# A change to a kernel

A Trainium2 kernel in Tile for eight cores. Each change is traced through the code before it is run; then its result is given, and at the end why.

## The inputs

From the reference program:

~~~python
D_MODEL = 1024
BATCH = 1
SEQ = 256
DEPTH = 2
MEM_LEN = 256
SSM_WIDTH = D_MODEL // 2
SSM_GROUP = 16
SSM_GROUPS = SSM_WIDTH // SSM_GROUP
SSM_STATE = 64
DIFF_WIDTH = D_MODEL - SSM_WIDTH
DIFF_HEADS = 4
DIFF_V_DIM = DIFF_WIDTH // DIFF_HEADS
DIFF_QK_DIM = DIFF_V_DIM // 2
MIX_WIDTH = SSM_WIDTH + DIFF_WIDTH
IN_PROJ_WIDTH = SSM_WIDTH + 3 * DIFF_WIDTH
XATTN_HEADS = 4
XATTN_HEAD_DIM = D_MODEL // XATTN_HEADS
D_FF = ((8 * D_MODEL // 3 + 127) // 128) * 128
NUM_BUCKETS = 32
MAX_DISTANCE = 128
Q_BLOCK = 128
EPS = 1e-6
kernel_name = "hybrid_s5_diffattn_macaron_decoder"
~~~

The reference program's inputs, by name, type and shape, before any split over the cores:

~~~text
x: bfloat16 [1, 256, 1024]
mem: bfloat16 [1, 256, 1024]
rel_bias: bfloat16 [32, 4]
ffn1_norm: bfloat16 [2, 1024]
ffn1_w_gate: bfloat16 [2, 1024, 2816]
ffn1_w_up: bfloat16 [2, 1024, 2816]
ffn1_w_down: bfloat16 [2, 2816, 1024]
mix_norm: bfloat16 [2, 1024]
w_in: bfloat16 [2, 1024, 2048]
ssm_lambda_re: bfloat16 [2, 32, 64]
ssm_lambda_im: bfloat16 [2, 32, 64]
ssm_b_re: bfloat16 [2, 32, 64, 16]
ssm_b_im: bfloat16 [2, 32, 64, 16]
ssm_c_re: bfloat16 [2, 32, 16, 64]
ssm_c_im: bfloat16 [2, 32, 16, 64]
ssm_d: bfloat16 [2, 32, 16]
ssm_log_dt: bfloat16 [2, 32]
ssm_w_glu: bfloat16 [2, 512, 1024]
ssm_b_glu: bfloat16 [2, 1024]
ssm_out_norm: bfloat16 [2, 512]
diff_lambda_q1: bfloat16 [2, 64]
diff_lambda_k1: bfloat16 [2, 64]
diff_lambda_q2: bfloat16 [2, 64]
diff_lambda_k2: bfloat16 [2, 64]
diff_subln: bfloat16 [2, 128]
w_out: bfloat16 [2, 1024, 1024]
xattn_norm: bfloat16 [2, 1024]
mem_norm: bfloat16 [2, 1024]
xattn_wq: bfloat16 [2, 1024, 1024]
xattn_wkv: bfloat16 [2, 1024, 2048]
xattn_wo: bfloat16 [2, 1024, 1024]
ffn2_norm: bfloat16 [2, 1024]
ffn2_w_gate: bfloat16 [2, 1024, 2816]
ffn2_w_up: bfloat16 [2, 1024, 2816]
ffn2_w_down: bfloat16 [2, 2816, 1024]
final_norm: bfloat16 [1024]
~~~

## The kernel

This version passes the check below. Parts that the changes do not touch are left out, as marked.

~~~python
import math
import ml_dtypes
import numpy as np
import concourse.bass as bass
from concourse import mybir
BF = mybir.dt.bfloat16
F16 = mybir.dt.float16
F32 = mybir.dt.float32
F32R = mybir.dt.float32r
ALU = mybir.AluOpType
ACT = mybir.ActivationFunctionType
AX = mybir.AxisListType
ALL8 = ("core_a", "core_b", "hbm")
Q4 = ("core_a", "core_b")
G8 = [list(range(8))]
L = 2
D = 1024
S = 256
F8 = 352
CH = ((0, 128), (128, 128), (256, 96))
EPS = 1e-6
MAGIC = 1.5 * 2.0**23
TURN = 6.283185
TWO = {"h", "hg", "sg", "g", "t", "xx", "hs", "ss", "e1", "full", "wide", "rB"}
# ... lines 25 to 64 left out
class K:
    def __init__(self, tc, ins, outs):
        self.tc = tc
        self.nc = tc.nc
        self.ins = ins
        self.out = outs[0]
    def mm(self, out, lhsT, rhs, start=True, stop=True, **kw):
        return self.nc.tensor.matmul(out, lhsT, rhs, start=start, stop=stop, **kw)
    def after(self, ins, name, reason):
        self.tc.add_manual_dep(
            ins,
            name,
            mybir.DependencyInfo(mybir.DependencyClass.Sync, mybir.DependencyReason.DATA),
            reason=reason,
        )
    def dma(self, out, in_):
        d = self.nc.sync.dma_start(out=out, in_=in_)
        if self.gate_ins is not None:
            self.after(d.ins, self.gate_ins, "keep the weight stream behind the exchange")
            self.gate_ins = None
        if self.window:
            if len(self.flight) >= self.window:
                self.after(d.ins, self.flight[-self.window], "few weight DMAs in flight")
            self.flight.append(d.ins.name)
        return d
    def gate(self, name, window=0):
        self.gate_ins = name
        self.window = window
        self.flight = []
    def warm(self, n):
        p = self.ps([128, 512], tag="B")
        for _ in range(n):
            self.mm(p[:], self.onesb[:], self.zeros[:])
    def ps(self, shape, dt=F32, tag="A"):
        return self.psum.tile(shape, dt, name=f"ps{tag}", tag=tag)
    def sb(self, shape, dt, tag, bufs=None):
        if bufs is None:
            bufs = 2 if tag in TWO else 1
        return self.work.tile(shape, dt, name=tag, tag=tag, bufs=bufs)
    def gather(self, items):
        tc = self.tc
        with tc.collective(replica_groups=G8, shared_outs=[d[:] for d, _ in items], sems=len(items)) as cc:
            incs = []
            for (dst, src), sem in zip(items, cc.sems):
                incs.append(cc.remote_dma_broadcast_einops(dst[:], src[:], remote_sem=sem, repeat="R p f -> S p R f"))
            for (dst, src), sem, inc in zip(items, cc.sems, incs):
                cc.wait_inc(sem, inc, acquire=[dst[:]])
    def resid(self, scale_ident):
        p = self.ps([128, S])
        self.mm(p[:], scale_ident[:], self.h[:], True, False)
        return p
    def send_hs(self, hs, sq):
        nc = self.nc
        p = self.ps([128, 2], tag="S")
        for i in range(2):
            self.mm(p[:, i : i + 1], sq[:, i * 128 : (i + 1) * 128], self.onesb[:, 0:1])
        ss = self.sb([128, 2], F32, "ss")
        nc.vector.tensor_copy(ss[:], p[:])
        hg = self.sb([128, 8, S], F16, "hg")
        sg = self.sb([128, 8, 2], F32, "sg")
        self.gather([(hg, hs), (sg, ss)])
        return hg, sg
    def next_from_psum(self, p, scale, gain):
        nc = self.nc
        hs = self.sb([128, S], F16, "hs")
        nc.vector.tensor_scalar(hs[:], p[:], self.vec16[:, gain : gain + 1], float(scale), ALU.mult, ALU.mult)
        sq = self.sb([128, S], BF, "sq")
        nc.scalar.activation(sq[:], p[:], ACT.Square, scale=float(scale))
        hn = self.sb([128, S], F32, "h")
        nc.vector.tensor_scalar(hn[:], p[:], float(scale), None, ALU.mult)
        self.h = hn
        return self.send_hs(hs, sq)
    def rstd(self, sg, dim, name, sc=16.0):
        nc = self.nc
        tot = self.sb([128, 2], F32, "tot" + name)
        i = nc.vector.tensor_reduce(tot[:], sg[:].rearrange("p r i -> p i r"), AX.X, ALU.add)
        self.landed = i.ins.name
        if self.on_land is not None:
            f, self.on_land = self.on_land, None
            f()
        ms = self.sb([128, 2], F32, "ms" + name)
        nc.vector.tensor_scalar(ms[:], tot[:], 1.0 / (dim * sc * sc), EPS / (sc * sc), ALU.mult, ALU.add)
        r = self.sb([128, 2], F32R, "r" + name)
        nc.gpsimd.tensor_tensor(r[:], ms[:], self.mhalf[:, 0:2], ALU.pow)
        return r
    def bcast(self, r):
        p = self.ps([128, S], tag="S")
        for i in range(2):
            self.mm(p[:, i * 128 : (i + 1) * 128], r[:, i : i + 1].to_broadcast([128, 128]), self.identr[:])
        return p
    def ffn(self, l, w, hg, sg, gain, fill=None, fill2=None, fill_r=None):
        nc = self.nc
        wg, wu, wd = w
        r = self.rstd(sg, D, "n")
        if fill_r is not None:
            fill_r()
        G, U, g, x2 = {}, {}, {}, {}
        acts = [None] * 3
        items = []
        def wcols(t, k, c):
            return t[:, k, c:256:2] if c < 2 else t[:, k, 256:352]
        def mg(c, ks=range(8)):
            cs = CH[c][1]
            if 0 in ks:
                G[c] = self.ps([128, S])
            for k in ks:
                self.mm(G[c][:cs], wcols(wg, k, c), hg[:, k, :], k == 0, k == 7)
        def mu(c, ks=range(8)):
            cs = CH[c][1]
            if 0 in ks:
                U[c] = self.ps([128, S])
            for k in ks:
                self.mm(U[c][:cs], wcols(wu, k, c), hg[:, k, :], k == 0, k == 7)
        def tanh(c, g):
            cs = CH[c][1]
            t = self.sb([128, S], F32, "t")
            nc.scalar.activation(t[:cs], g[:cs], ACT.Tanh, scale=0.5)
            return t
        def gate(c):
            cs = CH[c][1]
            g = self.sb([128, S], F32, "g")
            nc.vector.tensor_tensor(g[:cs], G[c][:cs], rB[:cs], ALU.mult)
            return tanh(c, g)
        def gate_a(c, t):
            cs = CH[c][1]
            xx = self.sb([128, S], F32, "xx")
            nc.vector.scalar_tensor_tensor(xx[:cs], t[:cs], 1.0, G[c][:cs], ALU.add, ALU.mult)
            return xx
        def gate_b(c, xx):
            cs = CH[c][1]
            x2 = self.sb([128, S], F32, "x2")
            nc.vector.tensor_tensor(x2[:cs], xx[:cs], rB2[:cs], ALU.mult)
            return x2
        def act(c, x2):
            cs = CH[c][1]
            a = self.sb([cs, S], F16, f"a{c}")
            nc.vector.tensor_tensor(a[:], x2[:cs], U[c][:cs], ALU.mult)
            ag = self.sb([cs, 8, S], F16, f"ag{c}")
            acts[c] = ag
            items.append((ag, a))
# ... lines 205 to 212 left out
        t0 = tanh(0, g0)
        rB = self.sb([128, S], F32, "rB")
        nc.scalar.copy(rB[:], pB[:])
        mg(1)
        rB2 = self.sb([128, S], F32, "rB2")
        nc.vector.scalar_tensor_tensor(rB2[:], rB[:], 1.0 / 16, rB[:], ALU.mult, ALU.mult)
        xx0 = gate_a(0, t0)
        act(0, gate_b(0, xx0))
        t1 = gate(1)
        mg(2)
        mu(1)
        t2 = gate(2)
        act(1, gate_b(1, gate_a(1, t1)))
        x22 = gate_b(2, gate_a(2, t2))
        mu(2)
        last = gain is None
        if last:
            pd = [self.ps([128, 128]) for a in range(2)]
            for a in range(2):
                self.mm(pd[a][:], self.h[:, a * 128 : (a + 1) * 128], self.identq[:], True, False)
        else:
            pd = self.resid(self.identq)
        act(2, x22)
# ... lines 236 to 239 left out
        for c, (c0, cs) in enumerate(CH):
# ... lines 241 to 256 left out
    def mixer(self, l, w, hg, sg, gain, fill0=None, fill1=None, fill_s=None, fill=None, fill_y=None, fill2=None, fill3=None):
# ... lines 258 to 273 left out
        rB = self.sb([128, S], F32, "rB")
# ... lines 275 to 281 left out
        def rot(j, eng):
            tab = self.tabs[:, 2 * l + j]
            m1 = self.sb([128, 2, S], F16, f"m1{j}")
            eng.tensor_tensor(m1[:], bu[j][:], tab[:, 0:1, :].to_broadcast([128, 2, S]), ALU.mult)
            m2 = self.sb([128, 2, S], F16, f"m2{j}")
            eng.tensor_tensor(m2[:], bu[j][:], tab[:, 1:2, :].to_broadcast([128, 2, S]), ALU.mult)
            return m1, m2
# ... lines 289 to 310 left out
        def wsum(j, m1, m2):
            ww = self.sb([128, 2, S], F16, f"ww{j}")
            nc.vector.tensor_tensor(ww[:, 0, :], m1[:, 0, :], m2[:, 1, :], ALU.add)
            nc.vector.tensor_tensor(ww[:, 1, :], m1[:, 1, :], m2[:, 0, :], ALU.subtract)
            return ww
        def scan(j, ww):
            yy = self.sb([128, 2, S], F16, f"yy{j}")
            for i in range(2):
                nc.vector.tensor_tensor_scan(
                    yy[:, i, :],
                    self.rdec[:, 2 * l + j : 2 * l + j + 1].to_broadcast([128, S]),
                    ww[:, i, :],
                    0.0,
                    ALU.mult,
                    ALU.add,
                )
            return yy
        def back(j, yy, q, eng):
            tab = self.tabs[:, 2 * l + j]
            pp = self.sb([128, 2, S], F16, f"pp{q}{j}")
            eng.tensor_tensor(pp[:], yy[:], tab[:, q : q + 1, :].to_broadcast([128, 2, S]), ALU.mult)
            return pp
# ... lines 333 to 339 left out
        P = self.sb([128, 2, S], F16, "P")
# ... lines 341 to 379 left out
        py = self.ps([128, S])
# ... lines 381 to 396 left out
        on = self.sb([128, 128], F16, "on")
# ... lines 398 to 470 left out
    def xkv_new(self, l):
        kx = self.const.tile([128, 2, S], F16, name=f"kx{l}", tag=f"kx{l}")
        vx = self.const.tile([128, 2, S], F16, name=f"vx{l}", tag=f"vx{l}")
        return kx, vx
    def xkv(self, l, w, kv, pieces):
        nc = self.nc
        wk, wv = w["wk"], w["wv"]
        kx, vx = kv
        mT = self.memT
        for q in pieces:
            t = q % 2
            p = self.ps([128, S], tag="B")
            for k in range(8):
                if q < 2:
                    self.mm(p[:], wk[:, k, t * 128 : (t + 1) * 128], mT[:, k, :], k == 0, k == 7)
                else:
                    self.mm(p[:], mT[:, k, t * 128 : (t + 1) * 128], wv[:, k, :], k == 0, k == 7)
            if q < 2:
                nc.vector.tensor_tensor(kx[:, t, :], p[:], self.rmB[:], ALU.mult)
            else:
                nc.scalar.activation(vx[:, t, :], p[:], ACT.Copy, scale=self.memr[:, t : t + 1].bitcast(F32))
    def xattn(self, l, w, kv, hg, sg, gain, fill=None, fill2=None):
        nc = self.nc
        wq, wo = w["wq"], w["wo"]
        kx, vx = kv
        qo = self.qoff_p
        r = self.rstd(sg, D, "x")
        ro = self.sb([128, 1], F32, "ro")
        nc.vector.tensor_scalar(ro[:], r[:, bass.ds(self.qb_v, 1)].bitcast(F32), 1.0 / 16, None, ALU.mult)
        qx = self.sb([128, 2, 128], F16, "qx")
        for t in range(2):
            p = self.ps([128, 128])
            for k in range(8):
                self.mm(p[:], wq[:, k, t * 128 : (t + 1) * 128], hg[:, k, bass.ds(qo, 128)], k == 0, k == 7)
            if t == 0:
                nc.vector.tensor_copy(qx[:, t, :], p[:])
            else:
                nc.scalar.copy(qx[:, t, :], p[:])
        psc = self.ps([128, S])
        for t in range(2):
            self.mm(psc[:], qx[:, t, :], kx[:, t, :], t == 0, t == 1)
        mx = self.sb([128, 1], F32, "xmx")
        nc.vector.tensor_reduce(mx[:], psc[:], AX.X, ALU.max, negate=True)
        nb = self.sb([128, 1], F32, "xnb")
        nc.vector.tensor_tensor(nb[:], mx[:], ro[:], ALU.mult)
        P = self.sb([128, S], F16, "xP")
        ls = self.sb([128, 1], F32, "xls")
        nc.scalar.activation(P[:], psc[:], ACT.Exp, bias=nb[:], scale=ro[:], accum_out=ls[:])
        pT = self.ps([128, 2, 128], F16, tag="B")
        for kb in range(2):
            nc.tensor.transpose(pT[:, kb, :], P[:, kb * 128 : (kb + 1) * 128], self.identh[:])
        rlr = self.sb([128, 1], F32R, "xrlr")
        with nc.allow_low_precision(reason="fp32r holds the reciprocal for a one-pass broadcast"):
            nc.vector.reciprocal(rlr[:], ls[:])
        PT = self.sb([128, 2, 128], F16, "xPT")
        nc.vector.tensor_copy(PT[:], pT[:])
        pl = self.ps([128, 128], tag="S")
        self.mm(pl[:], rlr[:].to_broadcast([128, 128]), self.identr[:])
        rlB = self.sb([128, 128], F32, "rlB")
        nc.scalar.copy(rlB[:], pl[:])
# ... lines 531 to 555 left out
    def gather_x(self, dst, src):
        tc = self.tc
        d = dst[:].rearrange("p r t q -> p r (t q)")
        with tc.collective(replica_groups=G8, shared_outs=[d], sems=1) as cc:
            inc = cc.remote_dma_broadcast_einops(
                d, src[:].rearrange("p t q -> p (t q)"), remote_sem=cc.sems[0], repeat="R p f -> S p R f"
            )
            cc.wait_inc(cc.sems[0], inc, acquire=[d])
    def load_ffn(self, l, nm):
        for f in self.load_ffn_parts(l, nm):
            f()
        return self.wf
    def load_ffn_parts(self, l, nm):
        ins = self.ins
        wg = self.wts.tile([128, 8, F8], BF, name=f"{nm}g{l}", tag="ffg", bufs=2)
        wu = self.wts.tile([128, 8, F8], BF, name=f"{nm}u{l}", tag="ffu", bufs=2)
        wd = self.wts.tile([128, 8, 2, 128], BF, name=f"{nm}d{l}", tag="ffd", bufs=2)
        wd2 = self.wts.tile([96, 8, 128], BF, name=f"{nm}e{l}", tag="ffe", bufs=2)
        self.wf = (wg, wu, (wd, wd2))
# ... lines 575 to 596 left out
    def load_mix(self, l):
        for f in self.load_mix_parts(l):
            f()
        return self.wm
    def load_mix_parts(self, l):
        ins = self.ins
        wz = self.wts.tile([128, 8, 448], BF, name=f"wz{l}", tag="wz")
        wglu = self.wts.tile([64, 8, 128], BF, name=f"wglu{l}", tag="wglu")
        woa = self.wts.tile([128, 4, 128], BF, name=f"woa{l}", tag="woa")
        wos = self.wts.tile([64, 8, 128], BF, name=f"wos{l}", tag="wos")
        self.wm = dict(wz=wz, wglu=wglu, woa=woa, wos=wos)
        src = ins["w_in"][l].rearrange("(k p) f -> p k f", p=128)
        gs = ins["ssm_w_glu"][l].rearrange("(r p) f -> p r f", p=64)
        parts = [lambda: self.dma(wz[:, :, 0:64], src[:, :, bass.ds(self.pid_s * 64, 64)])]
        for i in range(3):
            for h in range(2):
                parts.append(
                    lambda i=i, h=h: self.dma(
                        wz[:, 4 * h : 4 * h + 4, 64 + 128 * i : 192 + 128 * i],
                        src[:, 4 * h : 4 * h + 4, bass.ds(512 + 512 * i + (self.pid_s // 2) * 128, 128)],
                    )
                )
        for i in range(2):
            parts.append(
                lambda i=i: self.dma(
                    wglu[:, :, 64 * i : 64 * i + 64], gs[:, :, bass.ds(512 * i + self.pid_s * 64, 64)]
                )
            )
        parts.append(lambda: self.dma(woa[:], ins["w_out"][l, 512:1024, :].rearrange("(k p) f -> p k f", p=128)))
        parts.append(lambda: self.dma(wos[:], ins["w_out"][l, 0:512, :].rearrange("(k p) f -> p k f", p=64)))
        return parts
    def load_xkv(self, l):
        w = {}
        src = self.ins["xattn_wkv"][l].rearrange("(k p) f -> p k f", p=128)
        for i, nm in enumerate(("wk", "wv")):
            t = self.wts.tile([128, 8, 256], BF, name=f"{nm}{l}", tag=nm)
            for h in range(2):
                self.dma(
                    t[:, 4 * h : 4 * h + 4, :],
                    src[:, 4 * h : 4 * h + 4, bass.ds(1024 * i + (self.pid_s // 2) * 256, 256)],
                )
            w[nm] = t
        return w
    def load_xqo(self, l, w):
        ins = self.ins
        t = self.wts.tile([128, 8, 256], BF, name=f"wq{l}", tag="wq")
        src = ins["xattn_wq"][l].rearrange("(k p) f -> p k f", p=128)
        for h in range(2):
            self.dma(t[:, 4 * h : 4 * h + 4, :], src[:, 4 * h : 4 * h + 4, :])
        w["wq"] = t
        t = self.wts.tile([128, 8, 128], BF, name=f"wo{l}", tag="wo")
        self.dma(
            t[:].rearrange("p (h t) n -> p h t n", t=2),
            ins["xattn_wo"][l].rearrange("(h p t) n -> p h t n", h=4, t=2),
        )
        w["wo"] = t
    def setup_first(self):
        nc, ins = self.nc, self.ins
# ... lines 655 to 668 left out
        sy, sa, V = nc.sync, nc.scalar, nc.vector
        xs = c.tile([128, 2, D], BF, name="xs", tag="xs")
        xsrc = ins["x"][0].rearrange("(a p) f -> p a f", p=128)
        b1s = c.tile([128, 396], BF, name="b1s", tag="b1s")
        sa.dma_start(out=b1s[:], in_=b1[:])
        gn = c.tile([8, 128], BF, name="gn", tag="gn")
        sa.dma_start(out=gn[:], in_=ins["ffn1_norm"][0].rearrange("(k p) -> k p", p=128))
# ... lines 676 to 680 left out
        self.rest = fparts[8:]
        pim = c.tile([128, 4], BF, name="pim", tag="pim")
        pre = c.tile([128, 4], BF, name="pre", tag="pre")
        pdt = c.tile([128, 4], BF, name="pdt", tag="pdt")
        with nc.allow_non_contiguous_dma(reason="small columns"):
            b = ins["ssm_log_dt"][:]
            for g in range(2):
                nc.gpsimd.dma_start(
                    out=pdt[64 * g : 64 * g + 64, :],
                    in_=bass.AP(tensor=b.tensor, offset=b.offset + g, ap=[[0, 64], [2, 4]]),
                )
            nc.gpsimd.dma_start(out=pim[:], in_=ins["ssm_lambda_im"][:].rearrange("l (j g) p -> (g p) (l j)", g=2))
            nc.gpsimd.dma_start(out=pre[:], in_=ins["ssm_lambda_re"][:].rearrange("l (j g) p -> (g p) (l j)", g=2))
        self.zeros = c.tile([128, 512], BF, name="zeros", tag="zeros")
        V.memset(self.zeros[:], 0.0)
        self.onesb = c.tile([128, 128], BF, name="onesb", tag="onesb")
        V.memset(self.onesb[:], 1.0)
        self.mhalf = c.tile([128, 2], F32, name="mhalf", tag="mhalf")
        V.memset(self.mhalf[:], -0.5)
        sa.activation(self.sb([1, 1], F32, "junk1")[:], self.mhalf[0:1, 0:1], ACT.Tanh)
        self.warm(4)
        self.identb = b1s[:, 0:128]
        self.ramp = b1s[:, 128:384]
        self.mask = b1s[:, 384:392].rearrange("p (j b) -> p j b", j=2)
        self.cmask = b1s[0:64, 392:396]
        self.onesf = c.tile([1, 128], F32, name="onesf", tag="onesf")
        V.memset(self.onesf[:], 1.0)
        self.qz = c.tile([128, 2, 128], F16, name="qz", tag="qz")
        V.memset(self.qz[:], 0.0)
        self.rowsa = c.tile([7, 128], BF, name="rowsa", tag="rowsa")
        self.rowsb = c.tile([28, 128], BF, name="rowsb", tag="rowsb")
        V.memset(self.rowsa[:], 0.0)
        V.memset(self.rowsb[:], 0.0)
        self.hp = c.tile([128, 1], F32, name="hp", tag="hp")
        V.memset(self.hp[:], math.pi / 2)
        ident = {}
        for nm, dt in (("identh", F16), ("identf", F32), ("identr", F32R), ("identq", F32)):
            ident[nm] = c.tile([128, 128], dt, name=nm, tag=nm)
            setattr(self, nm, ident[nm])
        self.vec16 = c.tile([128, 8], F32, name="vec16", tag="vec16")
        V.tensor_copy(self.identr[:], self.identb)
        pg = self.ps([128, 8], BF, tag="S")
        nc.tensor.transpose(pg[:], gn[:], self.identb[0:8, 0:8])
        gcol = c.tile([128, 8], F32, name="gcol", tag="gcol")
        V.tensor_scalar(gcol[:], pg[:], 1.0 / 16, None, ALU.mult)
        hg = self.sb([128, 8, S], F16, "hg")
        ssq = c.tile([128, 2, 2], F32, name="ssq", tag="ssq")
        for k in range(8):
            p = self.ps([128, S], BF, tag="AAAAABBS"[k])
            for a in range(2):
                nc.tensor.transpose(p[:, a * 128 : (a + 1) * 128], xs[:, a, k * 128 : (k + 1) * 128], self.identb)
            if k in (2, 5):
                sa.activation(hg[:, k, :], p[:], ACT.Copy, scale=gcol[:, k : k + 1])
            else:
                V.tensor_scalar(hg[:, k, :], p[:], gcol[:, k : k + 1], None, ALU.mult)
            if k in (3, 7):
                for a in range(2):
                    junk = self.sb([128, 512], F16, "junk")
                    sa.activation(
                        junk[:],
                        xs[:, a, (k // 4) * 512 : (k // 4) * 512 + 512],
# ... lines 742 to 744 left out
        self.xs = xs
        self.pdt, self.pim, self.pre = pdt, pim, pre
        return hg, ssq
    def setup_h(self):
        nc = self.nc
        c = self.const
        V = nc.vector
        p = self.ps([128, S], BF, tag="B")
        for a in range(2):
            nc.tensor.transpose(p[:, a * 128 : (a + 1) * 128], self.xs[:, a, bass.ds(self.own_p, 128)], self.identb)
        V.tensor_scalar(self.identq[:], self.identb, 0.25, None, ALU.mult)
        h = self.sb([128, S], F32, "h")
        V.tensor_copy(h[:], p[:])
        self.h = h
        def t4(nm):
            return c.tile([128, 4], F32, name=nm, tag=nm)
        dt, ad, thn = t4("dt"), t4("ad"), t4("thn")
        lam = c.tile([128, 2, 4], F32, name="lam", tag="lam")
        nc.scalar.activation(dt[:], self.pdt[:], ACT.Exp)
        V.scalar_tensor_tensor(thn[:], self.pim[:], 1.0 / (2 * math.pi), dt[:], ALU.mult, ALU.mult)
        V.tensor_scalar(lam[:, 0, :], self.pre[:], -1e-4, None, ALU.min)
        V.tensor_tensor(ad[:], lam[:, 0, :], dt[:], ALU.mult)
        V.tensor_copy(lam[:, 1, :], self.pim[:])
        self.rdec = t4("rdec")
        nc.scalar.activation(self.rdec[:], ad[:], ACT.Exp)
        self.thn, self.lam = thn, lam
        self.tabs = c.tile([128, 4, 2, S], F16, name="tabs", tag="tabs")
        self.cs1 = c.tile([128, 2, 4], F32, name="cs1", tag="cs1")
        f1, fa1 = t4("f1"), t4("fa1")
        V.tensor_scalar(f1[:], thn[:], MAGIC, None, ALU.add)
        V.tensor_scalar(fa1[:], f1[:], -MAGIC, None, ALU.add)
        V.tensor_tensor(f1[:], thn[:], fa1[:], ALU.subtract)
        V.scalar_tensor_tensor(fa1[:], f1[:], -1.0, f1[:], ALU.mult, ALU.max)
        self.f1, self.fa1 = f1, fa1
    def setup_idents(self):
        V = self.nc.vector
        V.tensor_copy(self.identh[:], self.identb)
        V.tensor_copy(self.identf[:], self.identb)
    def angles(self, l):
        V = self.nc.vector
        fs = self.sb([128, 2, S], F32, "fs")
        fa = self.sb([128, 2, S], F32, "fa")
        for j in range(2):
            th = self.thn[:, 2 * l + j : 2 * l + j + 1]
            um = self.sb([128, S], F32, "tu")
            V.tensor_scalar(um[:], self.ramp, th, MAGIC, ALU.mult, ALU.add)
            ur = self.sb([128, S], F32, "tr")
            V.tensor_scalar(ur[:], um[:], -MAGIC, None, ALU.add)
            V.scalar_tensor_tensor(fs[:, j, :], self.ramp, th, ur[:], ALU.mult, ALU.subtract)
        self.fsa = fs, fa
    def trig(self, l):
        nc = self.nc
        A = nc.scalar
        if l == 0:
            A.activation(self.cs1[:, 1, :], self.f1[:], ACT.Sin, scale=TURN)
            A.activation(self.cs1[:, 0, :], self.fa1[:], ACT.Sin, scale=-TURN, bias=self.hp[:])
        fs, fa = self.fsa
        A.activation(fa[:], fs[:], ACT.Abs)
        t = self.tabs[:, 2 * l : 2 * l + 2]
        A.activation(t[:, :, 1, :], fs[:], ACT.Sin, scale=TURN)
        A.activation(t[:, :, 0, :], fa[:], ACT.Sin, scale=-TURN, bias=self.hp[:])
        A.activation(self.sb([1, 1], F32, "junk1")[:], self.mhalf[0:1, 0:1], ACT.Tanh)
    def load_small(self):
        nc, ins = self.nc, self.ins
        c = self.const
        sy = nc.sync
        b2s = c.tile([128, 640], BF, name="b2s", tag="b2s")
        self.b2s = b2s
        self.antid = b2s[:, 0:128]
        self.tab = c.tile([33, 1], BF, name="tab", tag="tab")
        nc.vector.memset(self.tab[:], 1.0)
        self.lq = c.tile([1, 4, 2, 64], BF, name="lq", tag="lq")
        self.br = c.tile([128, 4, 16], BF, name="brr", tag="brr")
        self.bi = c.tile([128, 4, 16], BF, name="bii", tag="bii")
        self.cr = c.tile([64, L, 64], BF, name="crr", tag="crr")
        self.ci = c.tile([64, L, 64], BF, name="cii", tag="cii")
        self.gfin = c.tile([128, 128], BF, name="gfin", tag="gfin")
# ... lines 822 to 837 left out
        ]
        late = [
            (rb[0:2, :], lambda: ins["xattn_norm"][:]),
            (rb[2:4, :], lambda: ins["ffn2_norm"][:]),
# ... lines 842 to 844 left out
            (rb[10:26, :], lambda: ins["mem_norm"][:].rearrange("l (k p) -> (l k) p", p=128)),
            (self.gfin[:], lambda: ins["final_norm"][:].unsqueeze(0).to_broadcast([128, 128])),
        ]
        mix = self.load_mix_parts(0)
        big = self.rest + mix[:5]
        while big or sm:
            if big:
                big.pop(0)()
            for _ in range(2 if len(sm) > len(big) else 1):
                if sm:
                    o, f = sm.pop(0)
                    sy.dma_start(out=o, in_=f())
        def after():
            mix[5]()
            mix[6]()
            self.load_mem()
            for o, f in late[:-1]:
                sy.dma_start(out=o, in_=f())
            for f in mix[7:]:
                f()
            sy.dma_start(out=late[-1][0], in_=late[-1][1]())
        self.late = after
    def setup_vec_a(self):
        nc = self.nc
        c = self.const
        V = nc.vector
        p = self.ps([128, 7], BF, tag="S")
        nc.tensor.transpose(p[:], self.rowsa[:], self.identb[0:7, 0:7])
        self.veca = c.tile([128, 7], F32, name="veca", tag="veca")
        V.tensor_copy(self.veca[:], p[:])
        V.tensor_scalar(self.vec16[:, 1:2], self.veca[:, 6:7], 1.0 / 16, None, ALU.mult)
        V.tensor_scalar(self.vec16[:, 2:4], self.veca[:, 0:2], 1.0 / 16, None, ALU.mult)
        self.subg = c.tile([128, L], F32, name="subg", tag="subg")
        for l in range(L):
            lam_init = 0.8 - 0.6 * math.exp(-0.3 * l)
            V.tensor_scalar(self.subg[:, l : l + 1], self.veca[:, 2 + l : 3 + l], 1.0 - lam_init, None, ALU.mult)
        self.BT = [[None, None] for _ in range(L)]
        self.CT = [[None, None] for _ in range(L)]
        self.Dd = [None, None]
    def setup_vec_b(self):
        nc = self.nc
        c = self.const
        V = nc.vector
        p = self.ps([128, 28], BF, tag="S")
        nc.tensor.transpose(p[:], self.rowsb[:], self.identb[0:28, 0:28])
        vec = c.tile([128, 28], F32, name="vecb", tag="vecb")
        nc.scalar.copy(vec[:], p[:])
        nc.scalar.activation(self.vec16[:, 4:8], vec[:, 0:4], ACT.Copy, scale=1.0 / 16)
        self.bv = vec[0:64, 4:6]
        self.bgh = c.tile([128, L], F32, name="bgh", tag="bgh")
        nc.scalar.activation(self.bgh[:], vec[:, 6:8], ACT.Copy, scale=0.5)
        self.song = vec[0:64, 8:10]
        self.gmem = vec[:, 10:26]
    def setup_mixer(self):
        nc, ins = self.nc, self.ins
        c = self.const
        p = self.ps([1, 512], tag="B")
        self.mm(p[:], self.tab[:], self.b2s[0:33, 128:640])
        tv = c.tile([1, 512], BF, name="tv", tag="tv")
        nc.scalar.copy(tv[:], p[:])
        tvd = self.dram.tile([1, 512], BF, name="tvd")
        nc.sync.dma_start(out=tvd[:], in_=tv[:])
        hk = c.tile([128, 384], BF, name="hk", tag="hk")
        base = tvd[0:1, 0:384]
        hsrc = bass.AP(tensor=base.tensor, offset=base.offset, ap=[[1, 128], [1, 384]])
        nc.sync.dma_start(out=hk[:], in_=hsrc)
        self.hk = hk
    def setup_z0(self):
        c = self.const
        V = self.nc.vector
        lam = self.lam
        sq2 = c.tile([128, 2, 4], F32, name="z0", tag="z0")
        V.tensor_tensor(sq2[:], lam[:], lam[:], ALU.mult)
        den = c.tile([128, 4], F32, name="z1", tag="z1")
        V.tensor_tensor(den[:], sq2[:, 0, :], sq2[:, 1, :], ALU.add)
        V.reciprocal(den[:], den[:])
        self.ld = c.tile([128, 2, 4], F32, name="z2", tag="z2")
        V.scalar_tensor_tensor(
            self.ld[:], lam[:], 64.0, den[:].unsqueeze(1).to_broadcast([128, 2, 4]), ALU.mult, ALU.mult
        )
    def setup_z(self):
        c = self.const
        V = self.nc.vector
        ld = self.ld
        x = c.tile([128, 2, 4], F32, name="z3", tag="z3")
        V.tensor_tensor(x[:], self.cs1[:], self.rdec[:].unsqueeze(1).to_broadcast([128, 2, 4]), ALU.mult)
        V.tensor_scalar(x[:, 0, :], x[:, 0, :], -1.0, None, ALU.add)
        pp = c.tile([128, 2, 4], F32, name="z4", tag="z4")
        qq = c.tile([128, 2, 4], F32, name="z5", tag="z5")
        f = c.tile([128, 2, 4], F32, name="z6", tag="z6")
        V.tensor_tensor(pp[:], x[:], ld[:], ALU.mult)
        V.tensor_tensor(qq[:, 0, :], x[:, 0, :], ld[:, 1, :], ALU.mult)
        V.tensor_tensor(qq[:, 1, :], x[:, 1, :], ld[:, 0, :], ALU.mult)
        V.tensor_tensor(f[:, 0, :], pp[:, 0, :], pp[:, 1, :], ALU.add)
        V.tensor_tensor(f[:, 1, :], qq[:, 1, :], qq[:, 0, :], ALU.subtract)
        fb = [f[:, i, :].unsqueeze(2).to_broadcast([128, 4, 16]) for i in range(2)]
        tt = [c.tile([128, 4, 16], F32, name=f"zt{i}", tag=f"zt{i}") for i in range(4)]
        V.tensor_tensor(tt[0][:], self.br[:], fb[0], ALU.mult)
        V.tensor_tensor(tt[1][:], self.bi[:], fb[1], ALU.mult)
        V.tensor_tensor(tt[2][:], self.bi[:], fb[0], ALU.mult)
        V.tensor_tensor(tt[3][:], self.br[:], fb[1], ALU.mult)
        self.bbar = c.tile([128, 2, 4, 16], F32, name="bbar", tag="bbar")
        V.tensor_tensor(self.bbar[:, 0, :, :], tt[0][:], tt[1][:], ALU.subtract)
        V.tensor_tensor(self.bbar[:, 1, :, :], tt[2][:], tt[3][:], ALU.add)
    def setup_lam(self):
        nc = self.nc
        c = self.const
        V = nc.vector
        lq = self.lq
        lp = c.tile([1, 2, 2, 64], F32, name="lp", tag="lp")
        for i in range(2):
            V.tensor_tensor(lp[:, i, :, :], lq[:, 2 * i, :, :], lq[:, 2 * i + 1, :, :], ALU.mult)
        ls = c.tile([1, 4], F32, name="lsum", tag="lsum")
        V.tensor_reduce(ls[:], lp[:].rearrange("p a l d -> p (a l) d"), AX.X, ALU.add)
        le = c.tile([1, 4], F32, name="lexp", tag="lexp")
        nc.scalar.activation(le[:], ls[:], ACT.Exp)
        lr = c.tile([1, 4], F32, name="lrow", tag="lrow")
        V.memset(lr[:], 1.0)
        for l in range(L):
            lam_init = 0.8 - 0.6 * math.exp(-0.3 * l)
            V.scalar_tensor_tensor(
                lr[:, 2 * l + 1 : 2 * l + 2], le[:, 2 + l : 3 + l], -lam_init, le[:, l : l + 1], ALU.add, ALU.subtract
            )
        self.lrow = lr
    def setup_lamc(self):
        p = self.ps([128, 4], tag="B")
        self.mm(p[:], self.onesf[0:1, :], self.lrow[:])
        self.lamc = self.const.tile([128, 4], F32, name="lamc", tag="lamc")
        self.nc.vector.tensor_copy(self.lamc[:], p[:])
    def setup_hank(self):
        self.hank = self.const.tile([128, S], BF, name="hank", tag="hank")
        self.nc.vector.tensor_copy(self.hank[:], self.hk[:, bass.ds(128 - self.qoff_v, S)])
    def setup_ssm_a(self, l):
        nc = self.nc
        V = nc.vector
        self.full = self.sb([128, 2, 2, 4, 16], F16, "full", bufs=1)
        for i in range(2):
            for j in range(2):
                V.tensor_tensor(
                    self.full[:, i, j, :, :],
                    self.bbar[:, i, 2 * l + j, :].unsqueeze(1).to_broadcast([128, 4, 16]),
                    self.mask[:, j, :].unsqueeze(2).to_broadcast([128, 4, 16]),
                    ALU.mult,
                )
    def setup_ssm_b(self, l):
        nc = self.nc
        c = self.const
        p = self.ps([64, 4, 128], F16, tag="B")
        for i in range(2):
            for j in range(2):
                nc.tensor.transpose(
                    p[:, 2 * i + j, :], self.full[:, i, j, :, :].rearrange("p b h -> p (b h)"), self.identh[:]
                )
        bt = c.tile([64, 4, 128], F16, name=f"BT{l}", tag=f"BT{l}")
        nc.scalar.copy(bt[:], p[:])
        self.BT[l] = [[bt[:, 2 * i + j, :] for i in range(2)] for j in range(2)]
        dd = c.tile([64, 64], BF, name=f"Dd{l}", tag=f"Dd{l}")
        nc.scalar.activation(dd[:], self.identb[0:64, 0:64], ACT.Copy, scale=self.veca[0:64, 4 + l : 5 + l])
        self.Dd[l] = dd
    def setup_c_a(self, l):
        V = self.nc.vector
        wide = self.sb([64, 2, 4, 64], BF, "wide", bufs=1)
        for i, srcc in enumerate((self.cr, self.ci)):
            V.tensor_tensor(
                wide[:, i, :, :],
                srcc[:, l, :].unsqueeze(1).to_broadcast([64, 4, 64]),
                self.cmask.unsqueeze(2).to_broadcast([64, 4, 64]),
                ALU.mult,
            )
        self.wide = wide
    def setup_c_b(self, l):
        nc = self.nc
        c = self.const
        p = self.ps([128, 2, 2, 64], BF, tag="B")
        for i in range(2):
            for j in range(2):
                nc.tensor.transpose(
                    p[:, i, j, :],
                    self.wide[:, i, 2 * j : 2 * j + 2, :].rearrange("p g n -> p (g n)"),
                    self.identb[0:64, 0:64],
                )
        ct = c.tile([128, 2, 64], BF, name=f"CT{l}", tag=f"CT{l}")
        nc.scalar.activation(ct[:], p[:, 0, :, :], ACT.Copy, scale=1.0 / 64)
        cn = c.tile([128, 2, 2, 64], BF, name=f"CN{l}", tag=f"CN{l}")
        nc.scalar.activation(cn[:], p[:], ACT.Copy, scale=-1.0 / 64)
        self.CT[l] = [[ct[:, j, :], cn[:, 0, j, :], cn[:, 1, j, :]] for j in range(2)]
    def load_mem(self):
        ms = self.const.tile([128, 2, D], BF, name="mem", tag="xs")
        self.nc.sync.dma_start(out=ms[:], in_=self.ins["mem"][0].rearrange("(a p) f -> p a f", p=128))
        self.ms = ms
    def setup_mem(self):
        nc = self.nc
        c = self.const
        ssq = c.tile([128, 2], F32, name="memssq", tag="memssq")
        for a in range(2):
            junk = self.sb([128, D], F16, "junkm")
            nc.scalar.activation(junk[:], self.ms[:, a, :], ACT.Square, accum_out=ssq[:, a : a + 1])
        m2 = c.tile([128, 2], F32, name="memms", tag="memms")
        nc.vector.tensor_scalar(m2[:], ssq[:], 1.0 / D, EPS, ALU.mult, ALU.add)
        self.memr = c.tile([128, 2], F32R, name="memr", tag="memr")
        nc.gpsimd.tensor_tensor(self.memr[:], m2[:], self.mhalf[:, 0:2], ALU.pow)
    def setup_memr(self):
        p = self.bcast(self.memr)
        self.rmB = self.const.tile([128, S], F32, name="rmB", tag="rmB")
        self.nc.scalar.copy(self.rmB[:], p[:])
    def setup_memraw(self, h):
        nc = self.nc
        if h == 0:
            self.memraw = self.const.tile([128, 8, S], F16, name="memraw", tag="memraw")
        p = self.ps([128, 4, S], BF)
        for k in range(4):
            for a in range(2):
                nc.tensor.transpose(
                    p[:, k, a * 128 : (a + 1) * 128],
                    self.ms[:, a, (4 * h + k) * 128 : (4 * h + k + 1) * 128],
                    self.identb,
                )
        nc.scalar.copy(self.memraw[:, 4 * h : 4 * h + 4, :], p[:])
    def setup_memT(self, l):
        V = self.nc.vector
        mT = self.const.tile([128, 8, S], F16, name=f"memT{l}", tag="memT")
        for k in range(8):
            V.tensor_scalar(mT[:, k, :], self.memraw[:, k, :], self.gmem[:, 8 * l + k : 8 * l + k + 1], None, ALU.mult)
        self.memT = mT
# ... lines 1069 to 1077 left out
        og = self.sb([128, 8, 2 * 128], BF, "hg")
        sg = self.sb([128, 8, 2], F32, "sg")
# ... lines 1080 to 1093 left out
    def run(self):
        tc, nc = self.tc, self.nc
        E = mybir.EngineType
        with (
# ... lines 1098 to 1101 left out
            tc.tile_pool(name="dram", bufs=1, space=bass.MemoryType.DRAM) as self.dram,
        ):
            class P:
                def tile(s, shape, dt, name, tag):
                    return psum.tile(shape, dt, name=name, tag=tag, bufs={"A": 5, "S": 1, "B": 2}[tag])
# ... lines 1107 to 1109 left out
    def body(self):
# ... lines 1111 to 1119 left out
        self.on_land = None
        hg, sg = self.setup_first()
        wf = self.wf
        self.pid_s = nc.sync.partition_id()
        self.load_small()
        wm = self.wm
        kvs = [self.xkv_new(l) for l in range(L)]
        def bulk(window, *loads):
            def go():
                self.gate(self.landed, window)
                for f in loads:
                    f()
            self.on_land = go
        def f1():
            self.setup_vec_a()
            self.setup_mixer()
            self.angles(0)
            self.trig(0)
            self.setup_z0()
            self.setup_z()
            self.setup_ssm_a(0)
        def f2():
            self.setup_idents()
            self.setup_ssm_b(0)
            self.setup_c_a(0)
            self.setup_c_b(0)
            self.setup_lam()
            self.setup_lamc()
            self.setup_hank()
            self.warm(3)
        hg, sg = self.ffn(0, wf, hg, sg, 2, f1, f2, self.setup_h)
        def ld1():
            self.wx = self.load_xkv(0)
            self.load_xqo(0, self.wx)
            self.wf2 = self.load_ffn(0, "ffn2")
        bulk(0, lambda: self.late(), ld1)
        def ms():
            self.setup_vec_b()
            self.setup_memraw(0)
        def my():
            self.setup_memraw(1)
            self.setup_mem()
            self.setup_memT(0)
        def m2():
            self.setup_memr()
            self.xkv(0, self.wx, kvs[0], (0, 1))
        hg, sg = self.mixer(
            0,
            wm,
            hg,
            sg,
            4,
            fill_s=ms,
            fill_y=my,
            fill2=m2,
            fill3=lambda: self.xkv(0, self.wx, kvs[0], (2, 3)),
        )
        wx = self.wx
        def ld2():
            self.wf1 = self.load_ffn(1, "ffn1")
        bulk(3, ld2)
        hg, sg = self.xattn(0, wx, kvs[0], hg, sg, 6)
        def ld3():
            self.wm1 = self.load_mix(1)
        bulk(3, ld3)
        def g1():
            self.angles(1)
            self.trig(1)
            self.setup_ssm_a(1)
            self.setup_c_a(1)
        def g2():
            self.setup_ssm_b(1)
            self.setup_c_b(1)
            self.setup_memT(1)
            self.warm(3)
        hg, sg = self.ffn(0, self.wf2, hg, sg, 1, g1, g2)
        def ld4():
            self.wx1 = self.load_xkv(1)
            self.load_xqo(1, self.wx1)
        bulk(3, ld4)
        hg, sg = self.ffn(1, self.wf1, hg, sg, 3)
        def ld5():
            self.wf2 = self.load_ffn(1, "ffn2")
        bulk(0, ld5)
        hg, sg = self.mixer(
            1,
            self.wm1,
            hg,
            sg,
            5,
# ... lines 1210 to 1212 left out
        hg, sg = self.xattn(1, self.wx1, kvs[1], hg, sg, 7)
        pd = self.ffn(1, self.wf2, hg, sg, None)
        self.final(pd)
def kernel(tc, ins, outs):
    K(tc, ins, outs).run()
~~~

## The check

Each version is built for the chip and then run in the instruction-level simulator with its race detector on. The run must end, and the outputs must be finite and agree with the reference within bounds. A version can fail by a data race, a semaphore race, a deadlock, NaN or inf, wrong values, a read of memory that it has not written, or a refusal by the build. The simulator fills memory that was never written with NaN and refuses most reads of bytes that still belong to an earlier tile. Tile gives a tile its slot at its first write; tiles of one tag take their slots in the order in which the code first writes them, while other ready work may be reordered; a deadlock over slots is found when the kernel is built.

## Change 1, to the kernel above

~~~diff
--- before.py
+++ after.py
@@ -152,7 +152,7 @@
         for i in range(2):
             self.mm(p[:, i * 128 : (i + 1) * 128], r[:, i : i + 1].to_broadcast([128, 128]), self.identr[:])
         return p
-    def ffn(self, l, w, hg, sg, gain, fill=None, fill2=None, fill_r=None):
+    def ffn(self, l, w, hg, sg, gain, fill=None, fill2=None, fill_r=None, fill_a0=None):
         nc = self.nc
         wg, wu, wd = w
         r = self.rstd(sg, D, "n")
@@ -183,7 +183,8 @@
         def gate(c):
             cs = CH[c][1]
             g = self.sb([128, S], F32, "g")
-            nc.vector.tensor_tensor(g[:cs], G[c][:cs], rB[:cs], ALU.mult)
+            i = nc.vector.tensor_tensor(g[:cs], G[c][:cs], rB[:cs], ALU.mult)
+            self.mark = i.ins.name
             return tanh(c, g)
         def gate_a(c, t):
             cs = CH[c][1]
@@ -198,7 +199,9 @@
         def act(c, x2):
             cs = CH[c][1]
             a = self.sb([cs, S], F16, f"a{c}")
-            nc.vector.tensor_tensor(a[:], x2[:cs], U[c][:cs], ALU.mult)
+            i = nc.vector.tensor_tensor(a[:], x2[:cs], U[c][:cs], ALU.mult)
+            if c == 2:
+                self.mark = i.ins.name
             ag = self.sb([cs, 8, S], F16, f"ag{c}")
             acts[c] = ag
             items.append((ag, a))
@@ -219,6 +222,8 @@
         xx0 = gate_a(0, t0)
         act(0, gate_b(0, xx0))
         t1 = gate(1)
+        if fill_a0 is not None:
+            fill_a0()
         mg(2)
         mu(1)
         t2 = gate(2)
@@ -489,7 +494,7 @@
                 nc.vector.tensor_tensor(kx[:, t, :], p[:], self.rmB[:], ALU.mult)
             else:
                 nc.scalar.activation(vx[:, t, :], p[:], ACT.Copy, scale=self.memr[:, t : t + 1].bitcast(F32))
-    def xattn(self, l, w, kv, hg, sg, gain, fill=None, fill2=None):
+    def xattn(self, l, w, kv, hg, sg, gain, fill=None, fill2=None, fill_v=None):
         nc = self.nc
         wq, wo = w["wq"], w["wo"]
         kx, vx = kv
@@ -516,6 +521,8 @@
         P = self.sb([128, S], F16, "xP")
         ls = self.sb([128, 1], F32, "xls")
         nc.scalar.activation(P[:], psc[:], ACT.Exp, bias=nb[:], scale=ro[:], accum_out=ls[:])
+        if fill_v is not None:
+            fill_v()
         pT = self.ps([128, 2, 128], F16, tag="B")
         for kb in range(2):
             nc.tensor.transpose(pT[:, kb, :], P[:, kb * 128 : (kb + 1) * 128], self.identh[:])
@@ -698,7 +705,7 @@
         self.mhalf = c.tile([128, 2], F32, name="mhalf", tag="mhalf")
         V.memset(self.mhalf[:], -0.5)
         sa.activation(self.sb([1, 1], F32, "junk1")[:], self.mhalf[0:1, 0:1], ACT.Tanh)
-        self.warm(4)
+        self.warm(2)
         self.identb = b1s[:, 0:128]
         self.ramp = b1s[:, 128:384]
         self.mask = b1s[:, 384:392].rearrange("p (j b) -> p j b", j=2)
@@ -729,10 +736,7 @@
             p = self.ps([128, S], BF, tag="AAAAABBS"[k])
             for a in range(2):
                 nc.tensor.transpose(p[:, a * 128 : (a + 1) * 128], xs[:, a, k * 128 : (k + 1) * 128], self.identb)
-            if k in (2, 5):
-                sa.activation(hg[:, k, :], p[:], ACT.Copy, scale=gcol[:, k : k + 1])
-            else:
-                V.tensor_scalar(hg[:, k, :], p[:], gcol[:, k : k + 1], None, ALU.mult)
+            V.tensor_scalar(hg[:, k, :], p[:], gcol[:, k : k + 1], None, ALU.mult)
             if k in (3, 7):
                 for a in range(2):
                     junk = self.sb([128, 512], F16, "junk")
@@ -758,28 +762,39 @@
         self.h = h
         def t4(nm):
             return c.tile([128, 4], F32, name=nm, tag=nm)
+        G = nc.gpsimd
         dt, ad, thn = t4("dt"), t4("ad"), t4("thn")
         lam = c.tile([128, 2, 4], F32, name="lam", tag="lam")
         nc.scalar.activation(dt[:], self.pdt[:], ACT.Exp)
-        V.scalar_tensor_tensor(thn[:], self.pim[:], 1.0 / (2 * math.pi), dt[:], ALU.mult, ALU.mult)
-        V.tensor_scalar(lam[:, 0, :], self.pre[:], -1e-4, None, ALU.min)
-        V.tensor_tensor(ad[:], lam[:, 0, :], dt[:], ALU.mult)
-        V.tensor_copy(lam[:, 1, :], self.pim[:])
+        G.tensor_scalar(thn[:], self.pim[:], 1.0 / (2 * math.pi), None, ALU.mult)
+        G.tensor_tensor(thn[:], thn[:], dt[:], ALU.mult)
+        G.tensor_scalar(lam[:, 0, :], self.pre[:], -1e-4, None, ALU.min)
+        G.tensor_tensor(ad[:], lam[:, 0, :], dt[:], ALU.mult)
+        G.tensor_copy(lam[:, 1, :], self.pim[:])
         self.rdec = t4("rdec")
         nc.scalar.activation(self.rdec[:], ad[:], ACT.Exp)
         self.thn, self.lam = thn, lam
         self.tabs = c.tile([128, 4, 2, S], F16, name="tabs", tag="tabs")
         self.cs1 = c.tile([128, 2, 4], F32, name="cs1", tag="cs1")
         f1, fa1 = t4("f1"), t4("fa1")
-        V.tensor_scalar(f1[:], thn[:], MAGIC, None, ALU.add)
-        V.tensor_scalar(fa1[:], f1[:], -MAGIC, None, ALU.add)
-        V.tensor_tensor(f1[:], thn[:], fa1[:], ALU.subtract)
-        V.scalar_tensor_tensor(fa1[:], f1[:], -1.0, f1[:], ALU.mult, ALU.max)
+        G.tensor_scalar(f1[:], thn[:], MAGIC, None, ALU.add)
+        G.tensor_scalar(fa1[:], f1[:], -MAGIC, None, ALU.add)
+        G.tensor_tensor(f1[:], thn[:], fa1[:], ALU.subtract)
+        G.tensor_scalar(fa1[:], f1[:], -1.0, None, ALU.mult)
+        G.tensor_tensor(fa1[:], f1[:], fa1[:], ALU.max)
         self.f1, self.fa1 = f1, fa1
+        sq2 = c.tile([128, 2, 4], F32, name="z0", tag="z0")
+        G.tensor_tensor(sq2[:], lam[:], lam[:], ALU.mult)
+        den = c.tile([128, 4], F32, name="z1", tag="z1")
+        G.tensor_tensor(den[:], sq2[:, 0, :], sq2[:, 1, :], ALU.add)
+        G.tensor_scalar(den[:], den[:], 1.0 / 64, None, ALU.mult)
+        self.ld = c.tile([128, 2, 4], F32, name="z2", tag="z2")
+        G.tensor_tensor(self.ld[:], lam[:], den[:].unsqueeze(1).to_broadcast([128, 2, 4]), ALU.divide)
     def setup_idents(self):
         V = self.nc.vector
         V.tensor_copy(self.identh[:], self.identb)
-        V.tensor_copy(self.identf[:], self.identb)
+        i = V.tensor_copy(self.identf[:], self.identb)
+        self.mark = i.ins.name
     def angles(self, l):
         V = self.nc.vector
         fs = self.sb([128, 2, S], F32, "fs")
@@ -846,7 +861,8 @@
             (self.gfin[:], lambda: ins["final_norm"][:].unsqueeze(0).to_broadcast([128, 128])),
         ]
         mix = self.load_mix_parts(0)
-        big = self.rest + mix[:5]
+        big = self.rest + mix[:1]
+        self.mix = mix
         while big or sm:
             if big:
                 big.pop(0)()
@@ -855,6 +871,7 @@
                     o, f = sm.pop(0)
                     sy.dma_start(out=o, in_=f())
         def after():
+            self.gate(self.mark)
             mix[5]()
             mix[6]()
             self.load_mem()
@@ -909,19 +926,6 @@
         hsrc = bass.AP(tensor=base.tensor, offset=base.offset, ap=[[1, 128], [1, 384]])
         nc.sync.dma_start(out=hk[:], in_=hsrc)
         self.hk = hk
-    def setup_z0(self):
-        c = self.const
-        V = self.nc.vector
-        lam = self.lam
-        sq2 = c.tile([128, 2, 4], F32, name="z0", tag="z0")
-        V.tensor_tensor(sq2[:], lam[:], lam[:], ALU.mult)
-        den = c.tile([128, 4], F32, name="z1", tag="z1")
-        V.tensor_tensor(den[:], sq2[:, 0, :], sq2[:, 1, :], ALU.add)
-        V.reciprocal(den[:], den[:])
-        self.ld = c.tile([128, 2, 4], F32, name="z2", tag="z2")
-        V.scalar_tensor_tensor(
-            self.ld[:], lam[:], 64.0, den[:].unsqueeze(1).to_broadcast([128, 2, 4]), ALU.mult, ALU.mult
-        )
     def setup_z(self):
         c = self.const
         V = self.nc.vector
@@ -1130,29 +1134,36 @@
                 for f in loads:
                     f()
             self.on_land = go
+        def fa():
+            self.gate(self.mark)
+            self.mix[1]()
+            self.mix[2]()
         def f1():
+            self.gate(self.mark)
+            self.mix[3]()
+            self.mix[4]()
             self.setup_vec_a()
             self.setup_mixer()
             self.angles(0)
             self.trig(0)
-            self.setup_z0()
             self.setup_z()
             self.setup_ssm_a(0)
         def f2():
             self.setup_idents()
+            self.late()
             self.setup_ssm_b(0)
             self.setup_c_a(0)
             self.setup_c_b(0)
+            self.warm(6)
             self.setup_lam()
             self.setup_lamc()
             self.setup_hank()
-            self.warm(3)
-        hg, sg = self.ffn(0, wf, hg, sg, 2, f1, f2, self.setup_h)
+        hg, sg = self.ffn(0, wf, hg, sg, 2, f1, f2, self.setup_h, fa)
         def ld1():
             self.wx = self.load_xkv(0)
             self.load_xqo(0, self.wx)
             self.wf2 = self.load_ffn(0, "ffn2")
-        bulk(0, lambda: self.late(), ld1)
+        bulk(3, ld1)
         def ms():
             self.setup_vec_b()
             self.setup_memraw(0)
@@ -1160,6 +1171,7 @@
             self.setup_memraw(1)
             self.setup_mem()
             self.setup_memT(0)
+            self.warm(5)
         def m2():
             self.setup_memr()
             self.xkv(0, self.wx, kvs[0], (0, 1))
@@ -1172,13 +1184,13 @@
             fill_s=ms,
             fill_y=my,
             fill2=m2,
-            fill3=lambda: self.xkv(0, self.wx, kvs[0], (2, 3)),
+            fill3=lambda: self.xkv(0, self.wx, kvs[0], (2,)),
         )
         wx = self.wx
         def ld2():
             self.wf1 = self.load_ffn(1, "ffn1")
         bulk(3, ld2)
-        hg, sg = self.xattn(0, wx, kvs[0], hg, sg, 6)
+        hg, sg = self.xattn(0, wx, kvs[0], hg, sg, 6, fill_v=lambda: self.xkv(0, wx, kvs[0], (3,)))
         def ld3():
             self.wm1 = self.load_mix(1)
         bulk(3, ld3)
~~~

### Trace

1. The hunks, in order.
- `ffn` gains `fill_a0`. `gate(c)` and `act(2)` store an instruction name in `self.mark`, and `fill_a0()` is called after `t1 = gate(1)`.
- `xattn` gains `fill_v`, called between the Exp and `pT` (PSUM tag B).
- `setup_first`: `warm(4)` becomes `warm(2)`, and all eight `hg[:, k, :]` evacuations go to VectorE.
- `setup_h`: the small [128,4] arithmetic moves to GpSimd, and the body of `setup_z0` (tags z0, z1, z2) moves in with a divide.
- `setup_idents` marks the `identf` copy.
- `load_small`: `big` takes `mix[:1]`, `self.mix` is stored, and `after()` gates on `self.mark`.
- `setup_z0` and its call go.
- `body`: `fa` and `f1` issue mix pieces 1 to 4, and `f2` calls `late`. `ld1` gets window 3, `warm` counts change (tag B), and xkv piece 3 moves into `xattn`.

2. Does every piece of the mix weights still get loaded once? `load_mix_parts` builds index 0 (wz columns 0:64), indices 1 to 6 (three i by two h), 7 and 8 (wglu), 9 (woa) and 10 (wos). Now 0 goes in `load_small`, 1 and 2 in `fa`, 3 and 4 in `f1`, 5 and 6 then `mix[7:]` in `after`. That is eleven of eleven, each once. Layer 1 uses `load_mix(1)`, which runs all its parts. The while loop in `load_small` still drains both lists, because its condition is `big or sm`.

3. Does each `gate` name an instruction that already exists?
- `fa` runs right after `gate(1)`, so `self.mark` is the VectorE product for chunk 1.
- `f1` runs at `fill`, whose call is in left-out lines. The mark is then at least that of `gate(1)`; after `act(2, x22)` it is the act product.
- `after` runs in `f2` behind `setup_idents()`, so the mark is the `identf` copy.

`self.dma` consumes `gate_ins` at the next weight DMA and clears it. `fa`, `f1` and `after` each follow their gate at once with a mix lambda that goes through `self.dma`, so no gate leaks to another stream.

4. Can the sync queue deadlock on those gates? The queue carries `load_small`'s DMAs, then mix 1 and 2 (waiting for gate(1)), mix 3 and 4, the `tvd` store and `hk` load, then `late`. The gate(1) product needs G[1] and rB; G[1] needs ffn1 weights, which `setup_first` issues before all of this. If the later mark is `act(2)`, it needs U[2], from the same weights.

The `identf` copy needs `identb` only, though VectorE work ahead of it in f1 needs `thn`, `cs1`, `br` and `bi`. `br` and `bi` are filled from `load_small`, whose list is partly left out, and `cs1` from ScalarE. None of it reads a mix piece. `setup_hank` reads `hk`, issued earlier on sync than `late`. No edge runs back to a gated DMA.

5. `load_mem` moves earlier: does its slot still free? `ms` has tag `xs`, so it takes the slot of the input tile. The printed readers of `xs` are `setup_first` and the two transposes in `setup_h`. `setup_h` is `fill_r`, called just after `rstd`, well ahead of f2. The write waits for those transposes, which depend on no sync DMA behind it. `rowsb` gets its late rows after the memset in `setup_first`, and is read in `setup_vec_b` inside the mixer.

6. Window 3 on `ld1`. Flight starts empty. DMAs 0, 1 and 2 (wk both halves, wv first half) go freely; DMA 3 waits for DMA 0, DMA 4 for DMA 1, and so on through wq, wo and the ffn2 parts. Each waits only on an earlier transfer of the same queue. The ffn2 tiles are the second of two slots (`bufs=2`), so no release is needed. `self.wx` is set by `on_land` in the mixer's `rstd`, before `m2` uses it, assuming the left-out mixer calls `rstd`; `ld1` used the same hook.

7. GpSimd arithmetic, operand by operand. `pim`, `pre`, `dt`, `thn`, `lam`, `f1`, `fa1` are all SBUF tiles, which matters because GpSimd has no PSUM access according to the Trainium skill's PSUM page. Every output is F32.
- `thn` = pim/(2π), then times dt: the same product.
- `f1 = thn + MAGIC` is written as fp32, so the rounding to an integer happens at the write; subtracting MAGIC and taking the difference follows as before.
- `fa1 = max(f1, -f1)` is the absolute value, and the elementwise overwrite has identical input and output patterns.

Consecutive GpSimd instructions are no barrier between its cores, the Trainium skill's GPSIMD page warns. Each core here reads only its own partitions' results, and Tile adds waits for the tile dependencies.

8. Is the new `ld` the same value? Before: `lam * 64 * (1/den)`. Now den is scaled by 1/64 and `ld = lam / (den/64)`, equal to 64·lam/den. Shapes: lam [128,2,4] against den [128,4] unsqueezed and broadcast to [128,2,4]. den is nonzero because lam[:,0,:] is at most -1e-4, whose square 1e-8 stays normal after division by 64. The passing code runs `ALU.pow` as a GpSimd `tensor_tensor`; for `ALU.divide` the Trainium skill does not say, so some chance of a build refusal remains. `setup_z` reads `self.ld` in f1, after `setup_h` wrote it.

9. Split xkv. Piece 2 writes `vx[:, 0, :]` in the mixer; piece 3 has t = 1 and writes `vx[:, 1, :]` in `xattn`. Is vx read before that? The scores use only `kx`, whose pieces 0 and 1 were done in `m2`. The use of `vx` lies in left-out lines after `rlB`, later than `fill_v`. `self.memT` is still layer 0's: `setup_memT(1)` comes in g2, and its slot waits for piece 3's matmuls. `wv` is replaced only by `ld4`. Layer 1's xattn passes no `fill_v`, and its pieces are in unchanged lines.

10. PSUM slots. Tag B has two. In `xattn` the piece-3 tile is read by ScalarE and released, then `pT` takes the other or the same slot; psc is in A. In f2, `setup_c_b`'s tile is evacuated, `warm(6)` writes one bank with no reader, and `setup_lamc` follows. `warm(5)` in `my` needs a B slot inside the mixer, where open B tiles are left out; its own tile frees after its last matmul. In `setup_first`, VectorE reads for k = 2 and 5 are PSUM bf16 reads with one tensor input, already the form of the other six.

11. Weighing. Each weight piece is issued once, gates point backwards, and the moved blocks precede their readers. The riskiest new access is the late write of `vx[:, 1, :]`; `fill_v()` standing before `pT` and the value product closes it. The remaining doubts are the GpSimd divide and the unseen B tiles around `fill_y`. The forecast is a pass.

Verdict before the run: it passes the check (chance of passing: 82 in 100).

### Result

The version was refused by the build.

~~~text
AssertionError: tensor_tensor on nc.gpsimd: max with in0 dt.float32, in1 dt.float32 and out dt.float32 has no Pool-engine datapath: with a floating-point out the Pool engine runs only pow, or add, subtract and mult on floating-point inputs (neuron-cc: NCC_IBIR766 "the Pool engine only supports pow/add/subtract/mult for float TensorTensor", or NCC_IXCG966 / NCC_IXCG083 when in0 is a 32- or 64-bit integer); use nc.vector.tensor_tensor
~~~

## Trying a fix

The message says that `tensor_tensor` on `nc.gpsimd` with `max`, float32 on both inputs and the output, has no datapath in the Pool engine, which runs only pow, add, subtract and mult there. The change's line `G.tensor_tensor(fa1[:], f1[:], fa1[:], ALU.max)` in `setup_h` is that call; before, VectorE did it in one `scalar_tensor_tensor`. Step 7 checked only its value. The build stops at the first refusal, so it had not reached `self.ld`, whose float `ALU.divide` is outside the same list. A repair has to form the absolute value and the quotient with operations that their engines run. Only these two need VectorE: the old fused line for `fa1`, and a reciprocal of the scaled `den`. The product with `lam` can stay on GpSimd, as can the rest of the moved arithmetic.

~~~diff
--- before.py
+++ after.py
@@ -781,6 +781,5 @@
         G.tensor_scalar(fa1[:], f1[:], -MAGIC, None, ALU.add)
         G.tensor_tensor(f1[:], thn[:], fa1[:], ALU.subtract)
-        G.tensor_scalar(fa1[:], f1[:], -1.0, None, ALU.mult)
-        G.tensor_tensor(fa1[:], f1[:], fa1[:], ALU.max)
+        V.scalar_tensor_tensor(fa1[:], f1[:], -1.0, f1[:], ALU.mult, ALU.max)
         self.f1, self.fa1 = f1, fa1
         sq2 = c.tile([128, 2, 4], F32, name="z0", tag="z0")
@@ -790,5 +789,6 @@
         G.tensor_scalar(den[:], den[:], 1.0 / 64, None, ALU.mult)
         self.ld = c.tile([128, 2, 4], F32, name="z2", tag="z2")
-        G.tensor_tensor(self.ld[:], lam[:], den[:].unsqueeze(1).to_broadcast([128, 2, 4]), ALU.divide)
+        V.reciprocal(den[:], den[:])
+        G.tensor_tensor(self.ld[:], lam[:], den[:].unsqueeze(1).to_broadcast([128, 2, 4]), ALU.mult)
     def setup_idents(self):
         V = self.nc.vector
~~~

GpSimd now runs only mult, add and subtract in the moved `tensor_tensor` calls, and `max` and the reciprocal run on VectorE as they did before. With `den` scaled by 1/64, its reciprocal is 64/den, so `ld` keeps its value. Tile orders the new crossings between the two engines, and no tile is added. What remains is a fault that the refusal hid, such as a PSUM slot of tag B around `fill_y` or the earlier weight stream. A pass is likely. Chance of passing: 79 in 100.

The patched version passed the check.

The run confirms that the patched version passes the check; it was not run on a chip. The patch cures the fault for the check. It gives up two operations of the move to GpSimd; the rest stays there. "Only these two need VectorE" is false: the message's list has pow, which could form the reciprocal on GpSimd, and `trig` already takes an absolute value with `ACT.Abs` on ScalarE. "Step 7 checked only its value" is also too strong: step 7 checked the operands' memory and the output's dtype as well, and left out the opcode. No run tested the `divide` hunk alone.

## Why change 1 failed

What decides is the opcode list of the build's own message; the operands' memory and dtype do not help. The selection table of the Trainium skill's GPSIMD page treats elementwise add, mul and max there as merely slower; the message decides. In the passing kernel both the maximum and the division's reciprocal stood on VectorE, which kept them outside the Pool rule.

On a chip. The build refuses this version, so no program exists and nothing reaches a chip.

The trace in hindsight. Step 7 is where it went wrong. It listed `fa1 = max(f1, -f1)`, checked memory, dtype and value ("is the absolute value"), and never asked whether Pool has that operation on floats. Its heading promised "operand by operand"; the opcode was left out. The printed code gave a hint: the passing kernel's visible direct Pool `tensor_tensor` calls use only `ALU.pow`, and the maximum was on VectorE.

Step 8 did ask about the opcode, but only for `ALU.divide`, and left it as "some chance of a build refusal". Its equality for `ld` holds, yet the operation falls outside the message's list. The patched version no longer has the divide. Step 11 then kept the divide and the unseen B tiles around `fill_y` as its doubts, ranked the `vx` write as the riskiest new access, and did not list the maximum. The patched version leaves the B tiles and the `vx` write as the change had them and passes. The `min` on GpSimd also stays and passes; it is a `tensor_scalar`, and the message's list is for `tensor_tensor`.

Step 6 has a slip: the first three `ld1` transfers do not all "go freely", since `bulk` calls `self.gate(self.landed, window)` and the first one waits on that name.

To carry over. When arithmetic moves from VectorE to GpSimd, check each opcode as well as memory and dtype: per this message a float-output Pool `tensor_tensor` has only pow, or add, subtract and mult on floating-point inputs, so `max` and `divide` need another engine or another form.
